# A change to a kernel

A Trainium2 kernel in raw Bass. Each change is traced through the code before it is run; then its result is given, and at the end why.

## The inputs

From the reference program:

~~~python
D_MODEL = 1024
BATCH = 1
SEQ = 1024
DEPTH = 1
DEC_BATCH = 8
DEC_SEQ = 16
PAST_LEN = 128
CHUNK = 64
MIX_WIDTH = D_MODEL
RMS_EPS = 1e-6
R_HEAD_DIM = 64
R_WIDTH = MIX_WIDTH // 2
R_HEADS = R_WIDTH // R_HEAD_DIM
R_DECAY_LORA = 64
R_AAA_LORA = 64
R_GATE_LORA = 160
P_RWKV = 3 * R_WIDTH + R_DECAY_LORA + R_AAA_LORA + R_GATE_LORA
R_SPLITS = (R_WIDTH, 2 * R_WIDTH, 3 * R_WIDTH, 3 * R_WIDTH + R_DECAY_LORA,
            3 * R_WIDTH + R_DECAY_LORA + R_AAA_LORA)
LN_X_EPS = 64e-5
L2_EPS = 1e-12
A_HEAD_DIM = 64
A_WIDTH = MIX_WIDTH - R_WIDTH
A_HEADS = A_WIDTH // A_HEAD_DIM
A_KV_HEADS = 2
A_GROUP = A_HEADS // A_KV_HEADS
A_KV_WIDTH = A_KV_HEADS * A_HEAD_DIM
A_SCALE = A_HEAD_DIM ** -0.5
WINDOW = 128
W_CHUNKS = WINDOW // CHUNK
BAND = (W_CHUNKS + 1) * CHUNK
P_TOTAL = P_RWKV + A_WIDTH + 2 * A_KV_WIDTH
PEER_HEADS = 8
PEER_QDIM = 256
PEER_HALF = PEER_QDIM // 2
N_KEYS = 128
N_EXPERTS = N_KEYS * N_KEYS
PEER_TOPK = 16
PEER_BLOCK = 256
~~~

The reference program's inputs, by name, type and shape:

~~~text
x_prompt: float32 [1, 1024, 1024]
x_sample: float32 [8, 16, 1024]
state_rwkv_shift: float32 [1, 8, 1, 1824]
state_rwkv_wkv: float32 [1, 8, 8, 64, 64]
cache_swa_k: float32 [1, 8, 128, 2, 64]
cache_swa_v: float32 [1, 8, 128, 2, 64]
norm_mix_g: float32 [1, 1024]
w_in: float32 [1, 1024, 2592]
rwkv_mu: float32 [1, 1824]
rwkv_w0: float32 [1, 512]
rwkv_w2: float32 [1, 64, 512]
rwkv_a0: float32 [1, 512]
rwkv_a2: float32 [1, 64, 512]
rwkv_g2: float32 [1, 160, 512]
rwkv_k_k: float32 [1, 512]
rwkv_k_a: float32 [1, 512]
rwkv_r_k: float32 [1, 8, 64]
rwkv_ln_w: float32 [1, 512]
rwkv_ln_b: float32 [1, 512]
attn_sinks: float32 [1, 8]
attn_out_g: float32 [1, 512]
w_out: float32 [1, 1024, 1024]
norm_ffn_g: float32 [1, 1024]
peer_w_q: float32 [1, 1024, 2048]
peer_key1: float32 [1, 128, 128]
peer_key2: float32 [1, 128, 128]
peer_down: float32 [1, 16384, 1024]
peer_up: float32 [1, 16384, 1024]
norm_final_g: float32 [1024]
~~~

## The kernel

This version passes the check below. Parts that the changes do not touch are left out, as marked.

~~~python
import math
from contextlib import ExitStack
import numpy as np
import concourse.bass as bass
from concourse import mybir
F32 = mybir.dt.float32
U32 = mybir.dt.uint32
ALU = mybir.AluOpType
ACT = mybir.ActivationFunctionType
AX = mybir.AxisListType
P = 128
D = 1024
SEQ = 1024
SAMPLES, STEPS = 8, 16
TOKENS = SEQ + SAMPLES * STEPS
TILES = TOKENS // P
PROMPT_TILES = SEQ // P
HEADS, HD = 8, 64
RW = HEADS * HD
LORA = 64
GLORA = 160
P_RWKV = 3 * RW + 2 * LORA + GLORA
Q0, K0, V0 = P_RWKV, P_RWKV + RW, P_RWKV + RW + 128
P_TOTAL = V0 + 128
KC = D // P
PAIRS = HEADS // 2
RMS_EPS = 1e-6
LN_EPS = 64e-5
L2_EPS = 1e-12
SCALE = HD ** -0.5
PGROUPS = 6
SPLIT_GROUP = 3
PG = P_TOTAL // PGROUPS
EXPERTS = 128 * 128
TOPK = 16
SLOTS = 8 * TOPK
MASK2, MASKN, IND, RC_COLS = 0, 256, 384, 392
TRI_X, TRI_I, TRI_S = MASK2, MASK2 + P, MASKN
DECAY = -math.exp(-0.5)
RKC, LNW, LNB, SINK = 0, RW, 2 * RW, 3 * RW
BC_COLS = 3 * RW + HEADS
NEG = -1e30
W0_ROW, A0_ROW, KK_ROW = 32, 64, 96
DVE_LINKS = 30
DVE_LINKS_SAMPLE = 46
ROUTE_LINKS = 41
END_LINKS = 4
class Signal:
    def __init__(self, ctx, nc, name, per=1, first=None):
        self.sem, self.per, self.first = ctx.enter_context(nc.semaphore(name)), per, first or per
    def due(self, t, k):
        return k if isinstance(t, int) and t == 0 else t * self.per + (self.first - self.per + k)
    def of(self, t):
        return self.first if isinstance(t, int) and t == 0 else self.per
class Link:
    def __init__(self, eng, ended, t):
        self.eng, self.ended, self.t, self.n = eng, ended, t, 0
    def __call__(self, ins):
        self.n += 1
        ins.then_inc(self.ended.sem, 1)
        self.eng.wait_ge(self.ended.sem, self.ended.due(self.t, self.n))
    def hold(self, ins, passed):
        self.n += 1
        ins.then_inc(self.ended.sem, 1)
        self.eng.wait_ge(self.ended.sem, self.ended.due(self.t, self.n)).then_inc(passed.sem, 1)
    def close(self):
        assert self.n == self.ended.of(self.t), (self.ended.sem, self.n, self.ended.of(self.t))
def row(vec):
    return vec.rearrange("(a n) -> a n", a=1)
def prepare(nc, A, C, W, spare, p_sample, ps):
    with ExitStack() as ctx:
        def sb(name, shape, dt=F32):
            return ctx.enter_context(nc.sbuf_tensor("pj_" + name, shape, dt))
        def signal(name, per=1):
            return Signal(ctx, nc, name, per)
        gain = sb("gain_col", [P, KC])
        ident = C["ident"]
# ... lines 78 to 108 left out
        def evacuations(g, odd):
            if g >= PGROUPS or g % 2 != odd:
                return []
            n = max(0, min(PG, P_RWKV - g * PG))
            return ([(p_sample[:, g * PG:g * PG + n], 0, g, n)] if n else []) + (
                [(pbuf[:, g * PG + n - P_RWKV:(g + 1) * PG - P_RWKV], n, g, PG - n)] if n < PG else [])
        block = ctx.enter_context(nc.Block())
        @block.sync
        def _(sp):
            def load(j):
                if j >= 3:
                    sp.wait_ge(squared.sem, j - 2)
                    sp.wait_ge(transposed.sem, j - 2)
                sp.dma_start(x[:, j % 3, :], A["x"][x_row(j):x_row(j) + P, :]).then_inc(x_loaded[j % 3].sem, 16)
            load(0)
            sp.dma_start(ident[:, :], A["ident"]).then_inc(const_loaded.sem, 16)
            sp.dma_start(gain[:, :], A["norm_mix_col"]).then_inc(const_loaded.sem, 16)
            for g in range(PGROUPS):
# ... lines 127 to 145 left out
        def _(pool):
            for n, z in enumerate(constant_zeros(C)):
                pool.memset(z, 0.0).then_inc(later_zeroed.sem, 1)
                pool.wait_ge(later_zeroed.sem, n + 1)
# ... lines 150 to 194 left out
            def transposes(j):
                pe.wait_ge(x_loaded[j % 3].sem, 16 * (j // 3 + 1))
                if j:
                    pe.wait_ge(hT_ready.sem, 2 * j)
                for k in range(KC):
                    last = pe.transpose(psT[:, k, :], x[:, j % 3, k * P:(k + 1) * P], ident[:, :])
                last.then_inc(transposed.sem, 1)
# ... lines 202 to 210 left out
CAND = [(0, 1, 0, 4), (1, 1, 0, 2), (2, 2, 0, 1),
        (0, 1, 4, 4), (1, 1, 2, 2), (2, 2, 1, 1), (4, 4, 0, 1),
        (0, 1, 8, 8), (1, 1, 4, 4), (2, 1, 2, 3), (3, 1, 2, 2), (4, 1, 1, 2), (5, 3, 1, 1), (8, 8, 0, 1)]
NCAND = sum(n * m for _, n, _, m in CAND)
RING = 12
DIAGS = 8
VECTOR_CREDIT = 8
WRING = 6
W_BLOCKS = 24
W_KEPT = (15, 19, 23)
MARKS = 71
BEGIN, LAST, END = 6, 7, MARKS + 4
STAGES = ((6, 2, 0.2), (7, 4, 0.2),
# ... lines 224 to 234 left out
ADD_LAG, PE_LAG = 1, 2
FIRST = ((3, 3, 0.2), (5, 6, 0.2), (7, 6, 0.2), (16, 18, 0.7), (25, 14, 0.6), (28, 8, 0.3), (38, 20, 0.4), (42, 7, 0.7),
# ... lines 237 to 239 left out
    upto, share, first, done = [0] * begin, {}, begin, 0
    for last, slots, on_vector in stages:
# ... lines 242 to 253 left out
    return upto, vector, [s for s in range(SLOTS) if s not in vector]
TABLES = (stage_tables(FIRST, 1), stage_tables(STAGES, BEGIN))
slots_upto, on_vector, on_pe = ((lambda t, n=n: TABLES[min(t, 1)][n]) for n in range(3))
class Experts:
    def __init__(self, t, *work, last):
        self.table, self.work, self.last, self.mark, self.done = slots_upto(t), work, last, 0, [0] * len(work)
    def upto(self, mark, table=None):
        table = table or self.table
        while self.mark < mark:
            self.mark += 1
            for n, (run, lag) in enumerate(self.work):
                end = table[max(0, min(self.mark - lag, len(table) - 1))]
                if end > self.done[n]:
                    run(range(self.done[n], end))
                    self.done[n] = end
    def finish(self):
        self.upto(END + PE_LAG)
        assert all(n == SLOTS for n in self.done)
        self.last()
    def alone(self):
        table = [0] * BEGIN + list(range(1, SLOTS + 1))
        self.upto(len(table) - 1 + PE_LAG, table)
        self.last()
class Turn:
    def __init__(self, ahead, experts):
        self.ahead, self.experts, self.mark = ahead, experts, 0
    def upto(self, mark):
        while self.mark < mark:
            self.mark += 1
            if self.ahead and self.mark < BEGIN:
                self.ahead.upto(MARKS + self.mark)
            if self.ahead and self.mark == BEGIN:
                self.ahead.upto(END + PE_LAG)
            if self.ahead and self.mark == LAST:
                self.ahead.finish()
            self.experts.upto(self.mark)
def streamed(t):
    return tuple(n for n in range(W_BLOCKS) if t == 0 or n not in W_KEPT)
PROJECTIONS = PROMPT_TILES * PGROUPS
SPLITS = PROMPT_TILES * -(-P_RWKV // PG)
PROJECTION_STAGES = ((1, 3), (2, 1), (4, 0), (7, 3), (16, 6), (25, 6), (28, 3), (38, 9), (48, 4), (60, 8), (MARKS, 5))
def projection_table():
    upto, first, done = [0], 1, 0
    for last, parts in PROJECTION_STAGES:
        upto += [round(done + parts * (m - first + 1) / (last - first + 1)) for m in range(first, last + 1)]
        first, done = last + 1, done + parts
    assert done == PROJECTIONS
    return upto
PROJECTIONS_UPTO = projection_table()
PROJECTION_ALONE = [19 <= next(m for m, n in enumerate(PROJECTIONS_UPTO) if n > i) <= 28 for i in range(PROJECTIONS)]
PROJECTION_BANK = [7 if PROJECTION_ALONE[i] else 6 + i % 2 for i in range(PROJECTIONS)]
assert any(PROJECTION_ALONE)
class Projections:
    def __init__(self, run, lag):
        self.run, self.lag, self.done = run, lag, 0
    def upto(self, mark):
        end = max(self.done, PROJECTIONS_UPTO[max(min(mark, 1), mark - self.lag)])
        self.run(range(self.done, end))
        self.done = end
    def finish(self):
        self.upto(MARKS + self.lag)
class Alone:
    def upto(self, mark):
        pass
def constants(nc, ctx):
    sb = lambda name, shape: ctx.enter_context(nc.sbuf_tensor("cn_" + name, shape, F32))
    return {
        "ident": sb("ident", [P, P]),
# ... lines 322 to 344 left out
def constant_zeros(C):
    return (C["w2a2"][0:LORA, RW:], C["w2a2"][LORA:P, 0:RW])
def mix_and_route(nc, A, C):
    with ExitStack() as ctx:
        def sb(name, shape, dt=F32):
            return ctx.enter_context(nc.sbuf_tensor("mx_" + name, shape, dt))
        def flag(name, per=1, first=None):
            return Signal(ctx, nc, name, per, first)
        ident, ident2, rc, bc, w2a2, g2a, g2b, keysT, iota = (C[n] for n in (
            "ident", "ident2", "rc", "bc", "w2a2", "g2a", "g2b", "keysT", "iota"))
# ... lines 355 to 369 left out
        S = sb("S", [P, PAIRS, HD])
# ... lines 371 to 376 left out
        def part(buf, at, shape):
            names = "abcd"[:len(buf.shape) - 1]
            flat = buf[tuple([slice(None)] * len(buf.shape))]
            if len(buf.shape) > 2:
                flat = flat.rearrange(f"p {' '.join(names)} -> p ({' '.join(names)})")
            n = math.prod(shape)
            flat = flat[:, at:at + n]
            if len(shape) == 2:
                flat = flat.rearrange("p (a b) -> p a b", b=shape[1])
            if len(shape) == 3:
                flat = flat.rearrange("p (a b c) -> p a b c", b=shape[1], c=shape[2])
            return flat
# ... lines 389 to 391 left out
        X = part(p_cur, 0, (HEADS, P))
# ... lines 393 to 398 left out
        G, H = (part(pqk, n * D, (4, PAIRS, HD)) for n in range(2))
# ... lines 400 to 415 left out
        ps = ctx.enter_context(nc.psum_tensor("mx_ps", [P, 8, 512], F32))
        bank = lambda n: ps[:, n, :]
        banks = lambda n, m: ps[:, n:n + m, :].rearrange("p b n -> p (b n)")
        ones = lambda at: loraT[at:at + 1, 2 * P:3 * P]
        v_of = lambda h: xs[:, 2 * RW + h * HD:2 * RW + (h + 1) * HD]
        GB = (0, 1, 4, 5)
# ... lines 422 to 455 left out
        w0_out = flag("w0_out")
        n_ready = flag("n_ready")
        x0_ready = flag("x0_ready")
        sq_out = flag("sq_out", 4, 3)
        sq_ready = flag("sq_ready", 4, 3)
        ap_out = flag("ap_out", 5, 4)
        x_ready = flag("x_ready", 5, 4)
# ... lines 463 to 529 left out
        def rows_sync(sp, src):
            sp.dma_start(xs[:, :], A["p_moved"][bass.ds(src, P), :]).then_inc(prev_in.sem, 16)
            sp.dma_start(p_kept, A["p_kept"][bass.ds(src, P), :]).then_inc(p_in.sem, 16)
            sp.dma_start(kac, row(A["k_a"]).to_broadcast([P, RW])).then_inc(vec_in.sem, 16)
# ... lines 534 to 559 left out
        def queries_sync(sp, t, m, src):
            sp.wait_ge(factors.sem, factors.due(t, 5))
            sp.dma_start(q_rows, proj[bass.ds(P + src, P), Q0:K0]).then_inc(q_in.sem, 16)
            if not m["sample"]:
                sp.wait_ge(n_out.sem, n_out.due(t, 1))
                sp.dma_start(m["kv"], proj[bass.ds(src, 2 * P), K0:P_TOTAL]
                             .rearrange("(n p) c -> p n c", p=P)).then_inc(kv_in.sem, 16)
                sp.dma_start(m["amask"], A["mask_prompt"][bass.ds(src, P), :]).then_inc(mask_in.sem, 16)
        def mix_scalar(act, t, m, slots):
            sample, nk, width = m["sample"], m["nk"], m["width"]
            blocks = lambda ap, n: ap.rearrange("p (a n) -> p a n", n=n)
            if not sample:
                act.wait_ge(tile_end.sem, tile_end.due(t, 0))
            slots.upto(1)
            act.wait_ge(xs_ready.sem, xs_ready.due(t, 1))
            act.activation(lora[:, 0:LORA], xs[:, 3 * RW:3 * RW + LORA], ACT.Tanh)
            act.activation(lora[:, LORA:2 * LORA], xs[:, 3 * RW + LORA:3 * RW + 2 * LORA], ACT.Copy)
            act.activation(lora[:, 2 * LORA:], xs[:, 3 * RW + 2 * LORA:P_RWKV], ACT.Sigmoid)\
               .then_inc(lora_in.sem, 1)
            slots.upto(2)
            act.wait_ge(loraT_out.sem, loraT_out.due(t, 1))
            act.activation(loraT[:, 0:2 * P], ps[:, 0, 0:2 * P], ACT.Copy)
            act.activation(loraT[0:GLORA - P, 2 * P:3 * P], ps[0:GLORA - P, 0, 2 * P:3 * P], ACT.Copy)\
               .then_inc(loraT_ready.sem, 1)
            act.wait_ge(kk_ss.sem, kk_ss.due(t, 1))
            act.activation(small[:, 1, :], small[:, 0, :], ACT.Sqrt).then_inc(kk_norm.sem, 1)
            act.wait_ge(lora_out.sem, lora_out.due(t, 1))
            act.activation(sa[:, :, :], ps[:, 1:3, :], ACT.Sigmoid).then_inc(sig_ready.sem, 1)
            slots.upto(5)
            act.wait_ge(cum_done.sem, cum_done.due(t, 1))
            act.activation(ex[:, 1, :], bank(4), ACT.Exp, scale=DECAY).then_inc(exps_ready.sem, 1)
            act.activation(ex[:, 2, :], bank(5), ACT.Exp, scale=-DECAY).then_inc(exps_ready.sem, 1)
            act.activation(ex[:, 0, :], bank(5), ACT.Exp, scale=DECAY).then_inc(exps_ready.sem, 1)
            act.activation(ex[:, 3, :], bank(0), ACT.Exp, scale=DECAY).then_inc(exps_ready.sem, 1)
            act.activation(pc[:, :, :], blocks(ps[:, 1, 0:32], 8), ACT.Exp, scale=DECAY).then_inc(exps_ready.sem, 1)
            slots.upto(7)
            for n, dst in enumerate((arT[:, :, 0:P], arT[:, :, P:2 * P], bT, kT)):
                act.wait_ge(facT_out.sem, facT_out.due(t, n + 1))
                act.activation(dst, blocks(bank(2 + n), P), ACT.Copy).then_inc(facT_ready.sem, 1)
            for o in range(2):
                act.activation(X[:, 4 * o:4 * o + 4, 0:HD],
                               fac[:, 0, :].rearrange("p (q o c) -> p o q c", o=2, c=HD)[:, o], ACT.Copy)
            slots.upto(11)
            act.wait_ge(w0_out.sem, w0_out.due(t, 1))
            act.activation(X[:, :, HD:P], blocks(bank(4), HD), ACT.Copy).then_inc(x0_ready.sem, 1)
            for i in range(m["applied"] - 1):
                slots.upto(12 + i)
                act.wait_ge(sq_out.sem, sq_out.due(t, i + 1))
                if i:
                    act.wait_ge(ap_out.sem, ap_out.due(t, i))
                ins = act.activation(pwT[:, i % 2, :, :], blocks(banks(2, 2), P), ACT.Copy)
                if i < m["applied"] - 2:
                    ins = act.activation(pw[:, (i + 1) % 2, :, :], blocks(banks(4, 2), P), ACT.Copy)
                ins.then_inc(sq_ready.sem, 1)
            slots.upto(17)
            act.wait_ge(y0_out.sem, y0_out.due(t, 1))
            act.activation(y[:, :], bank(3), ACT.Copy).then_inc(y0_ready.sem, 1)
            for n in range(m["maps"]):
                slots.upto(18 + n)
                if n >= 4:
                    act.wait_ge(st_out.sem, st_out.due(t, n - 3))
                    act.wait_ge(s_ready.sem, s_ready.due(t, n - 3))
                act.wait_ge(g_ready.sem, g_ready.due(t, n + 1))
                act.activation(H[:, n % 4, :, :], blocks(ps[:, GB[n % 4], 256:512], HD), ACT.Copy)\
                   .then_inc(h_ready.sem, 1)
            slots.upto(26)
            act.wait_ge(gn_var.sem, gn_var.due(t, 1))
            act.activation(small[:, 5, :], small[:, 4, :], ACT.Sqrt).then_inc(gn_std.sem, 1)
            slots.upto(28)
            act.wait_ge(qkT_out.sem, qkT_out.due(t, 1))
            act.activation(qT[:, :, :], blocks(bank(1), P), ACT.Copy)
            act.activation(m["keyT"], banks(m["kt_bank"], 3)[:, 0:nk * P], ACT.Copy).then_inc(qkT_ready.sem, 1)
            if sample:
                for h in range(HEADS):
                    d = h % 2
                    slots.upto(29 + h)
                    act.wait_ge(max_ready.sem, max_ready.due(t, h + 1))
                    act.activation(m["sc"][d], m["sc"][d], ACT.Exp, bias=ast[:, 2, h:h + 1],
                                   accum_out=ast[:, 3, h:h + 1]).then_inc(pr_ready.sem, 1)
                    act.wait_ge(prT_out.sem, prT_out.due(t, h + 1))
                    act.activation(m["prT"][d], bank(m["prT_bank"][d])[:, 0:width],
                                   ACT.Copy).then_inc(prT_ready.sem, 1)
                slots.upto(37)
                act.wait_ge(sink_in.sem, sink_in.due(t, 1))
                act.activation(ast[:, 4, :], ast[:, 4, :], ACT.Exp).then_inc(sink_exp.sem, 1)
            else:
                slots.upto(30)
                act.wait_ge(max_ready.sem, max_ready.due(t, 1))
# ... lines 648 to 654 left out
                for g in range(2):
                    slots.upto(32 + 2 * g)
                    act.wait_ge(prT_out.sem, prT_out.due(t, g + 1))
                    act.activation(m["prT"][g], banks(m["prT_bank"][g], 2), ACT.Copy).then_inc(prT_ready.sem, 1)
            slots.upto(38)
            act.wait_ge(o_var.sem, o_var.due(t, 1))
            act.activation(ast[:, 6, :], ast[:, 6, :], ACT.Sqrt).then_inc(o_std.sem, 1)
        def mix_vector(dve, t, m, slots):
            link = Link(dve, dve_link, t)
            sample, nk, width = m["sample"], m["nk"], m["width"]
            B = lambda c, n: bc[:, c:c + n]
            h3 = lambda ap: ap.rearrange("p (h c) -> p h c", c=HD)
            blocks = lambda ap, n: ap.rearrange("p (a n) -> p a n", n=n)
            per_head = lambda ap: ap.unsqueeze(2).to_broadcast([P, HEADS, HD])
            r, k, vv = (xs[:, n * RW:(n + 1) * RW] for n in range(3))
# ... lines 670 to 674 left out
            if sample:
                dve.wait_ge(prev_fix.sem, 16)
                link(dve.tensor_tensor(xs[:, :], xs[:, :], p_sample, ALU.subtract))
                link(dve.tensor_tensor(xs[:, :], xs[:, :], mu, ALU.mult))
            dve.tensor_tensor(xs[:, :], xs[:, :], p_sample if sample else p_kept, ALU.add).then_inc(xs_ready.sem, 1)
            dve.wait_ge(xs_ready.sem, xs_ready.due(t, 1))
            dve.wait_ge(kkc_out.sem, kkc_out.due(t, 1))
            link(dve.tensor_tensor(kk, k, bank(4), ALU.mult))
            link(dve.tensor_tensor(work, kk, kk, ALU.mult))
            dve.tensor_reduce(small[:, 0, :], h3(work), AX.X, ALU.add).then_inc(kk_ss.sem, 1)
# ... lines 685 to 708 left out
            if sample:
                dve.wait_ge(consts.sem, 32)
            for n, f in enumerate((work2, k2)):
                if sample:
                    link(dve.tensor_tensor(bk[:, n, :], f[:, :], ex[:, 3, :], ALU.mult))
                    dve.tensor_scalar(m["bk_odd"][:, n, :], bk[:, n, :], m["rowm"][:, 1:2], None, ALU.mult)
                    ins = dve.tensor_scalar(bk[:, n, :], bk[:, n, :], m["rowm"][:, 0:1], None, ALU.mult)
                else:
                    ins = dve.tensor_tensor(bk[:, n, :], f[:, :], ex[:, 3, :], ALU.mult)
            ins.then_inc(factors.sem, 1)
            m2 = rc[:, MASK2:MASK2 + 2 * P].unsqueeze(1).to_broadcast([P, PAIRS, 2 * P])
            at = 8
            for dst, out, ready, first in ((pqb, pb_out, pqb_ready, (0, 2)), (pqk, pk_out, pqk_ready, (4, 0))):
                for o in range(2):
                    slots.upto(at)
                    at += 1 if o == 0 else 0
                    dve.wait_ge(out.sem, out.due(t, o + 1))
                    dve.tensor_tensor(dst[:, o, :, :], blocks(banks(first[o], 2), 2 * P), m2, ALU.mult)\
                       .then_inc(ready.sem, 1)
            slots.upto(10)
            dve.wait_ge(n_out.sem, n_out.due(t, 1))
            dve.tensor_tensor(pw[:, 0, :, :], blocks(banks(2, 2), P),
                              rc[:, MASKN:MASKN + P].unsqueeze(1).to_broadcast([P, HEADS, P]), ALU.mult)\
               .then_inc(n_ready.sem, 1)
            for i in range(m["applied"]):
                slots.upto(12 + i)
                if i == 0:
                    dve.wait_ge(x0_ready.sem, x0_ready.due(t, 1))
                dve.wait_ge(ap_out.sem, ap_out.due(t, i + 1))
                dve.tensor_tensor(X, X, blocks(banks(0, 2), P), ALU.add).then_inc(x_ready.sem, 1)
            slots.upto(17)
            dve.wait_ge(rp_out.sem, rp_out.due(t, 1))
            ins = dve.tensor_tensor(rpT, blocks(bank(2), P), arT[:, :, P:2 * P], ALU.add)
            if sample:
                link(ins)
                cm = lambda e: m["colm"][:, e, :].unsqueeze(1).to_broadcast([P, PAIRS, P])
                dve.tensor_tensor(m["rpT_odd"][:, :, :], rpT, cm(1), ALU.mult)
                ins = dve.tensor_tensor(rpT, rpT, cm(0), ALU.mult)
            ins.then_inc(rp_ready.sem, 1)
            def decays(n):
                dve.wait_ge(exps_ready.sem, exps_ready.due(t, 5))
                first = m["column"](n)
                step = m["column"](n + 1) - first
                of = pc[:, :, first:first + 3 * step + 1:step].rearrange("p q n -> p n q").unsqueeze(3)
                link(dve.tensor_tensor(G[:, :, :, :], of.to_broadcast([P, 4, PAIRS, HD]),
                                       ident2[:, :].unsqueeze(1).unsqueeze(1).to_broadcast([P, 4, PAIRS, HD]), ALU.mult))
            def state_map(n):
                if n >= 4:
                    b = m["column"](n)
                    link(dve.tensor_tensor(G[:, n % 4, :, :], pc[:, :, b:b + 1].to_broadcast([P, PAIRS, HD]),
                                           ident2[:, :].unsqueeze(1).to_broadcast([P, PAIRS, HD]), ALU.mult))
                dve.wait_ge(gh_out.sem, gh_out.due(t, n + 1))
                dve.tensor_tensor(G[:, n % 4, :, :], G[:, n % 4, :, :], blocks(ps[:, GB[n % 4], 0:256], HD), ALU.add)\
                   .then_inc(g_ready.sem, 1)
            def next_state(n):
                dve.wait_ge(st_out.sem, st_out.due(t, n + 1))
                dve.wait_ge(h_ready.sem, h_ready.due(t, n + 1))
                dve.tensor_tensor(m["S"](m["column"](n)), blocks(ps[:, 2, 0:256], HD), H[:, n % 4, :, :],
                                  ALU.add)\
                   .then_inc(s_ready.sem, 1)
# ... lines 769 to 800 left out
            dve.wait_ge(gate_out.sem, gate_out.due(t, 1))
            dve.tensor_tensor(cat[:, 0:RW], y[:, :], bank(2), ALU.mult).then_inc(y_done.sem, 1)
            dve.wait_ge(mask_in.sem, mask_in.due(t, 16))
            def masked(dst, src, h):
                return dve.tensor_tensor_reduce(out=dst, in0=src, in1=m["amask"], scale=SCALE,
                                                scalar=bc[:, SINK + h:SINK + h + 1], op0=ALU.add, op1=ALU.max,
                                                accum_out=ast[:, 1, h:h + 1])
            if sample:
                for h in range(HEADS):
                    d = h % 2
                    dve.wait_ge(sc_out.sem, sc_out.due(t, h + 1))
                    if h >= 2:
                        dve.wait_ge(prT_out.sem, prT_out.due(t, h - 1))
                    link(masked(m["sc"][d], bank(m["sc_bank"][d])[:, 0:width], h))
                    dve.tensor_scalar(ast[:, 2, h:h + 1], ast[:, 1, h:h + 1], -1.0, None, ALU.mult)\
                       .then_inc(max_ready.sem, 1)
            else:
                for g in range(2):
                    slots.upto(29 + g)
                    dve.wait_ge(sc_out.sem, sc_out.due(t, g + 1))
                    for h in range(4 * g, 4 * g + 4):
                        at = (h % 4) * width
                        last = masked(m["sc"][:, h, :], banks(m["sc_bank"][g], 2)[:, at:at + width], h)
                link(last)
                dve.tensor_scalar(ast[:, 2, :], ast[:, 1, :], -1.0, None, ALU.mult).then_inc(max_ready.sem, 1)
# ... lines 826 to 830 left out
            dve.wait_ge(o_out.sem, o_out.due(t, o_out.of(t)))
            link(dve.tensor_tensor(h3(y[:, :]), h3(bank(m["o_bank"])), per_head(ast[:, 5, :]), ALU.mult))
            link(dve.tensor_tensor(work, y[:, :], y[:, :], ALU.mult))
            link(dve.tensor_reduce(ast[:, 6, :], h3(work), AX.X, ALU.add))
# ... lines 835 to 841 left out
        def key_gain(pe):
            pe.matmul(bank(4), ones(KK_ROW), g2b[KK_ROW:KK_ROW + 1, :], start=True, stop=True,
                      tile_position=(KK_ROW, 0)).then_inc(kkc_out.sem, 1)
        def mix_tensor(pe, t, m, slots):
# ... lines 846 to 852 left out
            pe.wait_ge(lora_in.sem, lora_in.due(t, 1))
            pe.transpose(ps[:, 0, 0:P], lora[:, 0:P], ident[:, :])
            pe.transpose(ps[:, 0, P:2 * P], lora[:, P:2 * P], ident[:, :])
            pe.transpose(ps[0:GLORA - P, 0, 2 * P:3 * P], lora[:, 2 * P:], ident[:, :]).then_inc(loraT_out.sem, 1)
            slots.upto(3)
            pe.wait_ge(loraT_ready.sem, loraT_ready.due(t, 1))
            for n, at in enumerate((W0_ROW, A0_ROW)):
                pe.matmul(bank(1 + n), loraT[:, 0:P], w2a2[:, n * RW:(n + 1) * RW], start=True, stop=False)
                last = pe.matmul(bank(1 + n), ones(at), g2b[at:at + 1, :], start=False, stop=True,
                                 tile_position=(at, 0))
            last.then_inc(lora_out.sem, 1)
            pe.wait_ge(sig_ready.sem, sig_ready.due(t, 1))
            pe.matmul(bank(4), rc[:, TRI_X:TRI_X + P], sa[:, 0, :], start=True, stop=True)
            pe.matmul(bank(5), rc[:, TRI_I:TRI_I + P], sa[:, 0, :], start=True, stop=True)
            pe.matmul(bank(0), rc[:, TRI_S:TRI_S + P], sa[:, 0, :], start=True, stop=True)
            for q in range(PAIRS):
                last = pe.matmul(ps[:, 1, 8 * q:8 * q + 8], sa[:, 0, q * P:(q + 1) * P], rc[:, IND:IND + 8],
                                 start=True, stop=True)
            last.then_inc(cum_done.sem, 1)
            slots.upto(7)
            pe.wait_ge(exps_ready.sem, exps_ready.due(t, 5))
            pe.wait_ge(factors.sem, factors.due(t, 5))
            for n in range(4):
                for q in range(PAIRS):
                    last = pe.transpose(ps[:, 2 + n, q * P:(q + 1) * P], fac[:, n, q * P:(q + 1) * P], ident[:, :])
                last.then_inc(facT_out.sem, 1)
            slots.upto(8)
            pe.wait_ge(facT_ready.sem, facT_ready.due(t, 4))
            def products(left, o, first, done):
                for q in range(PAIRS):
                    last = pe.matmul(ps[:, first + q // 2, (q % 2) * 256:(q % 2) * 256 + 256],
                                     left[half(o), q, :], arT[half(o), q, :], start=True, stop=True)
                last.then_inc(done.sem, 1)
            products(bT, 0, 0, pb_out)
            products(bT, 1, 2, pb_out)
            slots.upto(9)
            products(kT, 0, 4, pk_out)
            pe.wait_ge(pqb_ready.sem, pqb_ready.due(t, 1))
            products(kT, 1, 0, pk_out)
            pe.wait_ge(pqb_ready.sem, pqb_ready.due(t, 2))
            slots.upto(10)
            for o in range(2):
                for q in range(PAIRS):
                    last = pe.matmul(ps[:, 2 + o, q * P:(q + 1) * P], arT[half(o), q, 0:P], bT[half(o), q, :],
                                     start=True, stop=True)
            last.then_inc(n_out.sem, 1)
            slots.upto(11)
            pe.wait_ge(pqk_ready.sem, pqk_ready.due(t, 2))
            for o in range(2):
                for q in range(PAIRS):
                    last = pe.matmul(ps[:, 4, (4 * o + q) * HD:(4 * o + q + 1) * HD], pqk[:, o, q, 0:P],
                                     v_of(2 * q + o), start=True, stop=True)
            last.then_inc(w0_out.sem, 1)
            pe.wait_ge(n_ready.sem, n_ready.due(t, 1))
            for i in range(m["applied"]):
                slots.upto(12 + i)
                if i:
                    pe.wait_ge(sq_ready.sem, sq_ready.due(t, i))
                    pe.wait_ge(x_ready.sem, x_ready.due(t, i))
                else:
                    pe.wait_ge(x0_ready.sem, x0_ready.due(t, 1))
                powT = lambda h: pqb[:, h // 4, h % 4, 0:P] if i == 0 else pwT[:, (i - 1) % 2, h, :]
                if i < m["applied"] - 1:
                    for h in range(HEADS):
                        last = pe.matmul(ps[:, 2 + h // 4, (h % 4) * P:(h % 4 + 1) * P], pw[:, i % 2, h, :], powT(h),
                                         start=True, stop=True)
                    for h in range(HEADS if i < m["applied"] - 2 else 0):
                        last = pe.matmul(ps[:, 4 + h // 4, (h % 4) * P:(h % 4 + 1) * P], powT(h), pw[:, i % 2, h, :],
                                         start=True, stop=True)
                    last.then_inc(sq_out.sem, 1)
                for h in range(HEADS):
                    last = pe.matmul(ps[:, h // 4, (h % 4) * P:(h % 4 + 1) * P], powT(h), X[:, h, :],
                                     start=True, stop=True)
                last.then_inc(ap_out.sem, 1)
            slots.upto(17)
            pe.wait_ge(x_ready.sem, x_ready.due(t, m["applied"]))
            for o in range(2):
                for q in range(PAIRS):
                    last = pe.matmul(ps[half(o), 2, q * P:(q + 1) * P], X[:, 4 * o + q, 0:HD], pqb[:, o, q, P:2 * P],
                                     start=True, stop=True)
            last.then_inc(rp_out.sem, 1)
            for h in range(HEADS):
                o, q = h % 2, h // 2
                pe.matmul(ps[:, 3, h * HD:(h + 1) * HD], pqb[:, o, q, P:2 * P], X[:, 4 * o + q, HD:P],
                          start=True, stop=False)
                last = pe.matmul(ps[:, 3, h * HD:(h + 1) * HD], pqk[:, o, q, P:2 * P], v_of(h),
                                 start=False, stop=True)
            last.then_inc(y0_out.sem, 1)
            def transition(n):
                b = n % 4
                factor = m["bk_odd"] if n >= 4 else bk
                rows = slice(32 * b, 32 * b + 32)
                for h in range(HEADS):
                    o, q = h % 2, h // 2
                    beta = factor[rows, 0, h * HD:(h + 1) * HD]
                    kappa = factor[rows, 1, h * HD:(h + 1) * HD]
                    value = xs[rows, 2 * RW + h * HD:2 * RW + (h + 1) * HD]
                    tp = (32 * b, o * HD)
                    pe.matmul(ps[half(o), GB[b], q * HD:(q + 1) * HD], X[rows, 4 * o + q, 0:HD], beta,
                              start=True, stop=True, tile_position=tp)
                    pe.matmul(ps[half(o), GB[b], 256 + q * HD:256 + (q + 1) * HD], beta, X[rows, 4 * o + q, HD:P],
                              start=True, stop=False, tile_position=tp)
                    last = pe.matmul(ps[half(o), GB[b], 256 + q * HD:256 + (q + 1) * HD], kappa, value,
                                     start=False, stop=True, tile_position=tp)
                last.then_inc(gh_out.sem, 1)
            def state_product(n):
                for q in range(PAIRS):
                    for o in range(2):
                        last = pe.matmul(ps[half(o), 2, q * HD:(q + 1) * HD], G[half(o), n % 4, q, :],
                                         m["S"](m["column"](n))[half(o), q, :],
                                         start=True, stop=True, tile_position=(o * HD, o * HD))
                last.then_inc(st_out.sem, 1)
            for n in range(4):
# ... lines 966 to 969 left out
            for n in range(m["maps"]):
# ... lines 971 to 980 left out
                for q in range(PAIRS):
                    for o in range(2):
                        pe.matmul(ps[rows, m["y_banks"][o], q * HD:(q + 1) * HD], (m["rpT_odd"] if odd else rpT)[half(o), q, rows],
                                  m["S"](m["column"](n))[half(o), q, :], start=not sample or (q == 0 and not odd),
                                  stop=not sample or odd, skip_group_check=sample, tile_position=(o * HD, 32 * b))
# ... lines 986 to 994 left out
            if sample:
                pe.wait_ge(y_summed.sem, y_summed.due(t, 1))
            pe.matmul(bank(2), loraT[:, P:2 * P], g2a[:, :], start=True, stop=False)
            pe.matmul(bank(2), loraT[0:GLORA - P, 2 * P:3 * P], g2b[0:GLORA - P, :], start=False, stop=True)\
              .then_inc(gate_out.sem, 1)
            for j in range(4):
                pe.transpose(ps[:, 1, j * P:(j + 1) * P], q_rows[:, j * P:(j + 1) * P], ident[:, :])
            for n in range(nk):
                last = pe.transpose(ps[:, m["kt_bank"] + n // 4, (n % 4) * P:(n % 4 + 1) * P],
                                    m["kv"][:, n, 0:P], ident[:, :])
            last.then_inc(qkT_out.sem, 1)
            def scores(h):
                g = h // 4
                if h >= 2:
                    pe.wait_ge(max_ready.sem, max_ready.due(t, h - 1))
                out = m["sc_bank"][h % 2]
                for j in range(4):
                    pe.matmul(ps[32 * j:32 * j + 32, out, 0:2 * P], qT[half(g), h % 4, 32 * j:32 * j + 32],
                              m["keyT"][half(g), 2 * j * P:(2 * j + 2) * P], start=True, stop=True,
                              tile_position=(g * HD, 32 * j))
                pe.matmul(ps[:, out, 2 * P:3 * P], qT[half(g), h % 4, :],
                          m["keyT"][half(g), SAMPLES * P:], start=True, stop=True).then_inc(sc_out.sem, 1)
            def score_group(g):
                for n in range(4):
                    last = pe.matmul(ps[:, m["sc_bank"][g] + n // 2, (n % 2) * width:(n % 2 + 1) * width],
                                     qT[half(g), n, :], m["keyT"][half(g), :], start=True, stop=True)
                last.then_inc(sc_out.sem, 1)
            pe.wait_ge(qkT_ready.sem, qkT_ready.due(t, 1))
            if sample:
                scores(0)
                pe.wait_ge(y_done.sem, y_done.due(t, 1))
                for h in range(HEADS):
# ... lines 1027 to 1033 left out
                    for n in range(width // P):
                        last = pe.transpose(ps[:, m["prT_bank"][d], n * P:(n + 1) * P],
                                            m["sc"][d][:, n * P:(n + 1) * P], ident[:, :])
                    last.then_inc(prT_out.sem, 1)
                    pe.wait_ge(prT_ready.sem, prT_ready.due(t, h + 1))
# ... lines 1039 to 1046 left out
                    last.then_inc(o_out.sem, 1)
            else:
                score_group(0)
                pe.wait_ge(y_done.sem, y_done.due(t, 1))
                score_group(1)
                for g in range(2):
                    slots.upto(31 + g)
                    pe.wait_ge(pr_ready.sem, pr_ready.due(t, g + 1))
                    for n in range(8):
                        last = pe.transpose(ps[:, m["prT_bank"][g] + n // 4, (n % 4) * P:(n % 4 + 1) * P],
                                            m["sc"][:, 4 * g + n // 2, (n % 2) * P:(n % 2 + 1) * P], ident[:, :])
                    last.then_inc(prT_out.sem, 1)
                for g in range(2):
# ... lines 1060 to 1067 left out
        def w_block(n):
            return A["w_out"][n * P:(n + 1) * P, :] if n < KC else A["w_q"][n - KC]
        def route_sync(sp, t, xrow):
            sp.wait_ge(y_done.sem, y_done.due(t, 1))
            if t >= 2:
                sp.wait_ge(y_stored.sem, y_stored.due(t - 2, 16))
            sp.dma_start(x2_of(t), A["x"][bass.ds(xrow, P), :]).then_inc(x_in.sem, 16)
            blocks = streamed(t)
            for i, n in enumerate(blocks):
                if i >= WRING:
                    sp.wait_ge(w_used.sem, w_used.due(t, blocks[i - WRING] + 1))
                sp.dma_start(wring[i % WRING], w_block(n)).then_inc(w_loaded[i % WRING].sem, 16)
        def route_scalar(act, t, slots):
# ... lines 1081 to 1090 left out
            act.wait_ge(tT_out.sem, tT_out.due(t, 1))
            act.activation(aT, blocks(banks(0, 2)), ACT.Copy).then_inc(tT_ready.sem, 1)
            slots.upto(44)
            def queries(g):
                act.wait_ge(q_out.sem, q_out.due(t, g + 1))
                act.activation(s12[:, 4 * g:4 * g + 4, :], blocks(bank(2 + g)), ACT.Copy).then_inc(q_ready.sem, 1)
            def scores(g):
                act.wait_ge(sco_out.sem, sco_out.due(t, g + 1))
                act.activation(s12[:, 4 * g:4 * g + 4, :], blocks(bank(g)), ACT.Copy).then_inc(sco_ready.sem, 1)
            for g in range(4):
                slots.upto(45 + g)
# ... lines 1102 to 1110 left out
        def route_tensor(pe, t, slots, kept=None):
            tn = tn_of(t)
            def weights(n):
                if t and n in W_KEPT:
                    if t == 1 and n == W_KEPT[0]:
                        pe.wait_ge(kept_loaded.sem, 16 * len(W_KEPT))
                    return kept[:, W_KEPT.index(n), :]
                i = streamed(t).index(n)
                pe.wait_ge(w_loaded[i % WRING].sem, w_loaded[i % WRING].due(t, 16 * (i // WRING + 1)))
                return wring[i % WRING]
# ... lines 1121 to 1144 left out
            def scores(g):
                pe.wait_ge(q_ready.sem, q_ready.due(t, g + 1))
                for j in range(4):
                    last = pe.matmul(ps[:, g, j * P:(j + 1) * P], s12[:, 4 * g + j, :], keysT[:, j % 2, :],
                                     start=True, stop=True)
                last.then_inc(sco_out.sem, 1)
# ... lines 1151 to 1257 left out
        with ExitStack() as own:
            W = {"hT": own.enter_context(nc.sbuf_tensor("pj_hT", [P, PROMPT_TILES, KC, P], F32)),
                 "w": own.enter_context(nc.sbuf_tensor("pj_w", [P, 2, KC, PG], F32)),
                 "rstd": own.enter_context(nc.sbuf_tensor("pj_rstd", [P, TILES], F32))}
# ... lines 1262 to 1265 left out
            def sb1(name, shape):
                return own.enter_context(nc.sbuf_tensor("st_" + name, shape, F32))
            NK = SAMPLES + 1
# ... lines 1269 to 1369 left out
            def _(act):
                slots = projections_scalar(act)
                mix_scalar(act, 0, m, slots)
                route_scalar(act, 0, slots)
                slots.finish()
                for n in range(3):
                    act.wait_ge(proj_stored[n].sem, 16 * len(range(n, PROJECTIONS, 3)))
            @block.vector
            def _(dve):
                dve.memset(loraT[32:64, 2 * P:], 1.0)
                dve.memset(loraT[64:P, 2 * P:], 1.0).then_inc(ones_ready.sem, 1)
                mix_vector(dve, 0, m, none)
                route_vector(dve, 0, none)
            @block.tensor
            def _(pe):
                pe.wait_ge(ones_ready.sem, 1)
                slots = projections_tensor(pe)
                mix_tensor(pe, 0, m, slots)
                route_tensor(pe, 0, slots)
                slots.finish()
        with ExitStack() as own:
            def sb2(name, shape, dt=F32):
                return own.enter_context(nc.sbuf_tensor("ex_" + name, shape, dt))
# ... lines 1393 to 1405 left out
            def load_gain(sp, t):
                sp.wait_ge(tile_end.sem, tile_end.due(t, 0))
                sp.dma_start(gain_f, row(A["norm_final"]).to_broadcast([P, D])).then_inc(gain_f_in.sem, 16)
            def store_y(sp, t):
                sp.wait_ge(y_ready.sem, y_ready.due(t, 1))
                sp.dma_start(A["y"][bass.ds(t * P, P), :], x2_of(t)).then_inc(y_stored.sem, 16)
            def experts_gpsimd(pool, t):
                pool.wait_ge(handed.sem, handed.due(t, 1)).then_inc(row_free.sem, 1)
                for s in range(SLOTS):
                    g = t * SLOTS + s
                    if g >= RING:
                        u, old = divmod(g - RING, SLOTS)
                        used, on, credit = \
                            (dve_used, on_vector(u), VECTOR_CREDIT) if old in on_vector(u) else (pe_used, on_pe(u), DIAGS)
                        pool.wait_ge(used.sem, used.due(u, on.index(old) + 1 + credit)).then_inc(row_free.sem, 1)
                    pool.indirect_dma_start(rows[:, g % RING, :], None, A["experts"],
                                            bass.IndirectOffsetOnAxis(expert[:, t % 2, s:s + 1], 0))\
                        .then_inc(row_in[g % RING].sem, 16)
# ... lines 1424 to 1440 left out
                def last():
                    act.wait_ge(ssq2_ready.sem, ssq2_ready.due(t, 1))
                    act.activation(stat[:, 3:4], stat[:, 3:4], ACT.Sqrt).then_inc(std2_ready.sem, 1)
# ... lines 1444 to 1461 left out
                def dots(slots):
                    for s in slots:
                        g = t * SLOTS + s
                        r = g % RING
                        dve.wait_ge(row_in[r].sem, 16 * (g // RING + 1))
                        dve.tensor_tensor_reduce(out=down[:, r, :], in0=down[:, r, :], in1=tn[:, :],
                                                 scale=1.0, scalar=0.0, op0=ALU.mult, op1=ALU.add,
                                                 accum_out=coef[:, s:s + 1]).then_inc(dotted.sem, 1)
                def add(slots):
                    for s in slots:
                        if s in on_vector(t):
                            n, r = on_vector(t).index(s), (t * SLOTS + s) % RING
                            dve.wait_ge(coefs.sem, coefs.due(t, s + 1))
                            dve.wait_ge(dve_used.sem, dve_used.due(t, n + VECTOR_CREDIT))
                            dve.scalar_tensor_tensor(out=x2[:, :], in0=up[:, r, :], scalar=coef[:, s:s + 1],
                                                     in1=x2[:, :], op0=ALU.mult, op1=ALU.add)\
                               .then_inc(dve_used.sem, 1)
# ... lines 1479 to 1496 left out
            T = PROMPT_TILES
# ... lines 1498 to 1526 left out
            def _(pool):
                for t in range(T + 1):
                    experts_gpsimd(pool, t)
# ... lines 1530 to 1579 left out
def build(nc, A):
    A["proj"] = nc.dram_tensor("proj_rows", (P + TOKENS, P_TOTAL), F32, kind="Internal").ap()
    A["p_moved"] = nc.dram_tensor("moved_rows", (1 + SEQ, P_RWKV), F32, kind="Internal").ap()
    A["p_kept"] = nc.dram_tensor("kept_rows", (SEQ, P_RWKV), F32, kind="Internal").ap()
    with ExitStack() as ctx:
        C = constants(nc, ctx)
        mix_and_route(nc, A, C)
# ... lines 1587 to 1612 left out
OUTPUTS = {
# ... lines 1614 to 1617 left out
def kernel(**inputs):
# ... lines 1619 to 1644 left out
    A = {name: nc.dram_tensor(name, x.shape, F32, kind="ExternalInput").ap() for name, x in arrays.items()}
    A.update({name: nc.dram_tensor(name, shape, F32, kind="ExternalOutput").ap() for name, shape in OUTPUTS.items()})
# ... lines 1647 to 1656 left out
~~~

## The check

Each version is built for the chip and then run in the instruction-level simulator with its race detector on. The run must end, and the outputs must be finite and agree with the reference within bounds. A version can fail by a data race, a semaphore race, a deadlock, NaN or inf, wrong values, a read of memory that it has not written, or a refusal by the build. The simulator fills memory that was never written with NaN and refuses most reads of bytes that still belong to an earlier tile. The race detector takes semaphore waits and drains, with what follows from them, as order. Queue order serves between TensorE's matmuls and transposes, except in the row-tile case below; on another engine it does not order a compute instruction's write after an earlier compute instruction's read, whatever the distance. It also counts as data races, when nothing orders them, two engines on one PSUM bank and 32-partition quadrant, reads included; two matmuls from different row tiles of one tiling mode into one bank and quadrant; and two Pool instructions in which different Q7 cores both read or both write the same 16 partitions, the cores being counted from each operand's start partition. A wait on an engine's compute instruction covers its earlier compute instructions. Most reads of SBUF or PSUM bytes last written under another tensor's name are refused, padding included.

## Change 1, to the kernel above

~~~diff
--- before.py
+++ after.py
@@ -605,12 +605,15 @@
             for i in range(m["applied"] - 1):
                 slots.upto(12 + i)
                 act.wait_ge(sq_out.sem, sq_out.due(t, i + 1))
-                if i:
-                    act.wait_ge(ap_out.sem, ap_out.due(t, i))
                 ins = act.activation(pwT[:, i % 2, :, :], blocks(banks(2, 2), P), ACT.Copy)
                 if i < m["applied"] - 2:
                     ins = act.activation(pw[:, (i + 1) % 2, :, :], blocks(banks(4, 2), P), ACT.Copy)
                 ins.then_inc(sq_ready.sem, 1)
+                act.wait_ge(ap_out.sem, ap_out.due(t, i + 1))
+                act.activation(X, blocks(banks(0, 2), P), ACT.Copy).then_inc(x_ready.sem, 1)
+            slots.upto(16)
+            act.wait_ge(ap_out.sem, ap_out.due(t, m["applied"]))
+            act.activation(X, blocks(banks(0, 2), P), ACT.Copy).then_inc(x_ready.sem, 1)
             slots.upto(17)
             act.wait_ge(y0_out.sem, y0_out.due(t, 1))
             act.activation(y[:, :], bank(3), ACT.Copy).then_inc(y0_ready.sem, 1)
@@ -730,12 +733,6 @@
             dve.tensor_tensor(pw[:, 0, :, :], blocks(banks(2, 2), P),
                               rc[:, MASKN:MASKN + P].unsqueeze(1).to_broadcast([P, HEADS, P]), ALU.mult)\
                .then_inc(n_ready.sem, 1)
-            for i in range(m["applied"]):
-                slots.upto(12 + i)
-                if i == 0:
-                    dve.wait_ge(x0_ready.sem, x0_ready.due(t, 1))
-                dve.wait_ge(ap_out.sem, ap_out.due(t, i + 1))
-                dve.tensor_tensor(X, X, blocks(banks(0, 2), P), ALU.add).then_inc(x_ready.sem, 1)
             slots.upto(17)
             dve.wait_ge(rp_out.sem, rp_out.due(t, 1))
             ins = dve.tensor_tensor(rpT, blocks(bank(2), P), arT[:, :, P:2 * P], ALU.add)
@@ -908,9 +905,6 @@
                 slots.upto(12 + i)
                 if i:
                     pe.wait_ge(sq_ready.sem, sq_ready.due(t, i))
-                    pe.wait_ge(x_ready.sem, x_ready.due(t, i))
-                else:
-                    pe.wait_ge(x0_ready.sem, x0_ready.due(t, 1))
                 powT = lambda h: pqb[:, h // 4, h % 4, 0:P] if i == 0 else pwT[:, (i - 1) % 2, h, :]
                 if i < m["applied"] - 1:
                     for h in range(HEADS):
@@ -920,9 +914,15 @@
                         last = pe.matmul(ps[:, 4 + h // 4, (h % 4) * P:(h % 4 + 1) * P], powT(h), pw[:, i % 2, h, :],
                                          start=True, stop=True)
                     last.then_inc(sq_out.sem, 1)
+                if i:
+                    pe.wait_ge(x_ready.sem, x_ready.due(t, i))
+                else:
+                    pe.wait_ge(x0_ready.sem, x0_ready.due(t, 1))
+                    for c in range(2):
+                        pe.matmul(bank(c), ident[:, :], X[:, 4 * c:4 * c + 4, :], start=True, stop=True)
                 for h in range(HEADS):
                     last = pe.matmul(ps[:, h // 4, (h % 4) * P:(h % 4 + 1) * P], powT(h), X[:, h, :],
-                                     start=True, stop=True)
+                                     start=False, stop=True, skip_group_check=True)
                 last.then_inc(ap_out.sem, 1)
             slots.upto(17)
             pe.wait_ge(x_ready.sem, x_ready.due(t, m["applied"]))
~~~

### Trace

1. The diff, hunk by hunk.
- `mix_scalar`: drops `if i: act.wait_ge(ap_out...)` ahead of the `pwT` copy. Adds, in each trip, a wait for `ap_out` i+1 and an ACT copy of banks 0-1 into `X` with `x_ready`. Adds a last such copy after `slots.upto(16)`.
- `mix_vector`: drops the loop that added banks 0-1 into `X`, with its waits for `x0_ready` and `ap_out` and its slots 12 to 16.
- `mix_tensor`, first part: drops the waits for `x_ready` and `x0_ready` ahead of the squaring matmuls.
- `mix_tensor`, second part: puts those waits after the squarings. At i = 0 adds two identity matmuls of `X` into banks 0 and 1 with `start=True`. The applying matmuls become `start=False`.

2. Semaphore totals. `x_ready` is `flag("x_ready", 5, 4)`, so 4 increments at tile 0 and 5 later. ACT gives `applied - 1` in the loop plus one after it, which is `applied`. PE waits up to `x_ready.due(t, m["applied"])`. The removed DVE loop gave the same number, and in the printed lines `x_ready` now has one incrementing engine. `ap_out` still rises once per trip. The totals agree.

3. Values. Are the sums the same? At i = 0 bank 0 gets `X[:, 0:4, :]` and bank 1 `X[:, 4:8, :]`: `X[:, 4*c:4*c+4, :]` is 4 × 128 = 512 fp32 columns, exactly one bank. `start=True` clears the bits of the bank and sets those of all 512 columns. Then `powT(h)` times `X[:, h, :]` is added, giving X + M·X. ACT copies that to `X`. At i = 1 the bank still holds X1 and M²·X1 is added. This is the old recurrence. The squarings use banks 2-5 and the projections use banks 6-7 by `PROJECTION_BANK`, so nothing printed clears banks 0-1 in between. TensorE queue order serves between the identity and applying matmuls, which are full-array ones.

4. Banks 0-1, earlier owner. `products(kT, 1, 0, pk_out)` writes banks 0-1 and DVE reads them for `pqk_ready` 2. PE executes `pe.wait_ge(pqk_ready.sem, pqk_ready.due(t, 2))` before the w0 matmuls, hence before the identity matmuls. Closed.

5. Banks 0-1, ACT read against the next write. ACT waits `ap_out` i+1 before its copy; PE at trip i+1 waits `x_ready` i+1 before writing these banks. After the last trip PE waits for `x_ready` of `applied`. The squarings that may overlap the ACT copy touch banks 2-5 only. Closed.

6. `pwT` reuse without the removed ACT wait. At i = 2 ACT overwrites `pwT[:, 0]`, last read by PE trip 1 (`(1 - 1) % 2 = 0`). ACT has already passed `ap_out.due(t, 2)` at the end of its trip 1. For `pw[:, (i+1) % 2]` the last squaring reader is covered by the `sq_out` wait. Closed.

7. `X` itself. ACT overwrites it only after `ap_out` i+1, which covers the applying and identity matmuls reading it. The first overwrite follows ACT's own X writes, through PE's `x0_ready` wait and then `ap_out`. Ordered.

8. DVE's removed waits. `rpT` is written after `rp_out`, which PE issues after `x_ready` of `applied`. That in turn follows every `ap_out`. DVE's slots 11 to 17 are now issued at `slots.upto(17)` with no mix wait between, which only removes blocking. The bodies of some slot work are left out and are not guessed at.

9. Deadlock by the new ACT waits? For the prompt (`applied` 5), ACT trip i waits `ap_out` i+1. PE needs `sq_ready` i and `x_ready` i for that, both from ACT's trip i-1. For i = 0 it needs `x0_ready`, which ACT gives before its loop. At the end, `ap_out` 5 needs PE through `slots.upto(16)`, and ACT has passed `slots.upto(16)` as well. No cycle appears in the printed lines.

10. The moved waits at i = 0. What did `x0_ready` protect besides `X`? PE writes w0 into bank 4: `ps[:, 4, (4 * o + q) * HD:...]`, then increments `w0_out`. ACT waits for it and runs `act.activation(X[:, :, HD:P], blocks(bank(4), HD), ACT.Copy).then_inc(x0_ready.sem, 1)`, a read of all of bank 4. PE in the new version goes on: wait `n_ready`, `slots.upto(12)`, then at i = 0 no further mix wait, eight matmuls into banks 2-3, then eight into `ps[:, 4 + h // 4, ...]`. For h = 0 to 3 that is bank 4, columns 0-511, on all partitions. The guard `if i < m["applied"] - 2` is 0 < 2 at tile 0 and 0 < 3 later, so the writes happen. Only afterwards comes `pe.wait_ge(x0_ready.sem, ...)`.

11. Does another line order them? `n_ready` comes from DVE, which waits `n_out`, issued before the w0 matmuls. It says nothing of ACT's w0 copy. DVE's earlier pk waits say nothing of it either. The squarings' operands are `pw[:, 0]` from DVE and `pqb` from DVE. `slots.upto(12)` on PE at tile 0 is a call into the projections, whose waits are left out; ACT runs its mark-11 slots before the w0 copy and its mark-12 slots after. Nothing printed makes PE wait on a post-copy ACT instruction. In the old code the `else` branch waiting for `x0_ready` stood before all squarings and was the only printed order.

12. Later trips. At i = 1 the squarings overwrite banks 2-5 after `sq_ready` 1, which follows ACT's copies of them. Only i = 0 is open.

13. Operand legality. fp32 matmul into a 512-column bank, ACT reading two PSUM banks and writing SBUF: nothing here breaks a rule. The Trainium skill's page "PSUM — Partial Sum Buffer" says two engines on one bank and quadrant at once collide, reads included, and that readers then mostly get wrong data.

14. Weighing. The arithmetic, counts, `pwT` reuse and banks 0-1 hold. The one fault is PE's first squaring into bank 4 with no order after ACT's read of w0 from bank 4. It would arise at tile 0 and recur each tile. The race detector should report it before wrong values are compared. Forecast: a data race.

Verdict before the run: it fails with a data race (chance of passing: 4 in 100).

### Result

The version failed with a data race.

~~~text
PsumBankConflict: PSUM bank conflict (core 0): Activation READ(mx_ps) and the earlier PE WRITE(mx_ps) both use PSUM bank 4, partitions 0-31, and nothing orders them: the earlier instruction is PE instruction #273 and engine Activation is only synchronized with PE instructions through #263.
Prior Instruction I-1908 :  PE Matmult out=[dt.float32@mx_ps_set+2176:[[4096, 128], [1, 128]]] in=[dt.float32@mx_ex_set+128:[[2048, 128], [1, 128]], dt.float32@mx_pqb_set+256:[[2048, 128], [1, 128]]] start_tensor_calc=True stop_tensor_calc=True tile_size=(128, 128) tile_position=(0, 0) 
Current Instruction I-949 : ACT Activation wait:S[w0_out]>=1 out=[dt.float32@mx_p_cur_set+64:[[1536, 128], [128, 8], [1, 64]]] in=[dt.float32@mx_ps_set+2048:[[4096, 128], [1, 512]], 0, 1, 0] func=ActivationFunctionType.Copy  update:S[x0_ready]++1
~~~

## Trying a fix

Steps 10 and 11 already found it. ACT I-949 reads all 512 columns at +2048, bank 4, and raises `x0_ready`; PE instruction #273 (I-1908) is the h = 1 squaring at +2176. ACT knows PE only through #263. The repair must put PE's `x0_ready` wait before its bank 4 squarings.

~~~diff
--- before.py
+++ after.py
@@ -911,4 +911,6 @@
                         last = pe.matmul(ps[:, 2 + h // 4, (h % 4) * P:(h % 4 + 1) * P], pw[:, i % 2, h, :], powT(h),
                                          start=True, stop=True)
+                    if i == 0:
+                        pe.wait_ge(x0_ready.sem, x0_ready.due(t, 1))
                     for h in range(HEADS if i < m["applied"] - 2 else 0):
                         last = pe.matmul(ps[:, 4 + h // 4, (h % 4) * P:(h % 4 + 1) * P], powT(h), pw[:, i % 2, h, :],
@@ -918,5 +920,4 @@
                     pe.wait_ge(x_ready.sem, x_ready.due(t, i))
                 else:
-                    pe.wait_ge(x0_ready.sem, x0_ready.due(t, 1))
                     for c in range(2):
                         pe.matmul(bank(c), ident[:, :], X[:, 4 * c:4 * c + 4, :], start=True, stop=True)
~~~

PE now waits for ACT's bank 4 read before squaring there, and the same wait still precedes the identity matmuls. `sq_out` 1 again follows `x0_ready`, so ACT's first `pwT` write also follows its earlier reads. No count changes, and ACT reaches `x0_ready` without needing a squaring, so no cycle arises. The remaining risk is a fault hidden behind this one, in left-out slot work or in the accumulation on banks 0-1; that seems small. Chance of passing: 88 in 100.

The patched version passed the check.

The pass confirms the placement: `x0_ready` now comes after the eight squarings into banks 2-3 and before those that start in bank 4. That cures the fault under the check; the version was not run on a chip. Only the overlap of the bank 4-5 squarings with ACT's w0 copy is given up. The accumulation in banks 0-1 and ACT's copies into `X` stay, and no second fault showed.

## Why change 1 failed

Two engines may not use one PSUM bank and quadrant with nothing ordering them, reads included. The rule is in the check and in the Trainium skill's page "PSUM — Partial Sum Buffer". Before the change, the `else` branch ahead of all squarings held PE until ACT had read w0. By that page a chip is exposed as well: an overlap raises `PSUM_COLLISION` and spoils reads. An early PE write would also replace w0 (not run).

The trace in hindsight. The trace's forecast was right and so was its cause. Steps 10 and 11 decided it, and their guards recount as 0 < 2 with four applications and 0 < 3 with five.

The failing run settles the doubt in step 11 for the reported instance: `slots.upto(12)` did not order the pair. Steps 8 and 9 rested partly on left-out slot bodies. The patched version keeps the accumulation in banks 0-1 and ACT's copies into `X`, and its pass bears out steps 3 to 9 there under the check.

To carry over. When a semaphore wait moves below some matmuls, list what the signalling instruction and the earlier ones that the wait covers, on its engine or through that engine's own waits, read and write, PSUM banks and quadrants included. Then check whether the matmuls now ahead of the wait conflict with any of it, and whether another wait still orders them.
